# A change to a kernel

A Trainium2 kernel in Tile. Each change is traced through the code before it is run; then its result is given, and at the end why.

## The inputs

From the reference program:

~~~python
D_MODEL = 2048
BATCH = 1
SEQ = 512
DEPTH = 2
HEAD_DIM = 128
ROPE_THETA = 10000.0
NORM_EPS = 1e-6
BLOCK_Q = 128
D_FF = 1536
A_HEADS = 6
A_PATTERNS = ((128, 1), (512, 4), (2048, 16))
B_HEADS = 4
B_Q_LORA = 384
B_KV_LORA = 256
B_NOPE = 64
B_ROPE = 32
B_V = 128
D_MIX_EVEN = A_HEADS * HEAD_DIM + B_HEADS * B_V
EVEN_SPLITS = (A_HEADS * HEAD_DIM, A_HEADS * HEAD_DIM, A_HEADS * HEAD_DIM, B_Q_LORA, B_KV_LORA, B_ROPE)
IN_EVEN = sum(EVEN_SPLITS)
C_WINDOWS = (2, 4, 8, 16)
C_GROUPS = len(C_WINDOWS)
C_GROUP_DIM = 128
C_WIDTH = C_GROUPS * C_GROUP_DIM
D_HEADS = 4
D_MIX_ODD = C_WIDTH + D_HEADS * HEAD_DIM
ODD_SPLITS = (C_WIDTH, D_HEADS * HEAD_DIM, D_HEADS * HEAD_DIM, D_HEADS * HEAD_DIM)
IN_ODD = sum(ODD_SPLITS)
N_EVEN = (DEPTH + 1) // 2
N_ODD = DEPTH // 2
kernel_name = "hybrid_dilated_mla_pool_stickbreak_macaron"
_drawn_inputs = setup_inputs
def setup_inputs(seed: int = 0) -> dict:
    key = jax.random.key(seed)
    ks = jax.random.split(key, 20)
    f32 = jnp.float32
    def nrm(k, shape, fan_in):
        return jax.random.normal(k, shape, f32) * (fan_in ** -0.5)
    def gain(k, shape):
        return 1.0 + 0.02 * jax.random.normal(k, shape, f32)
    x = jax.random.normal(ks[0], (BATCH, SEQ, D_MODEL), f32)
    offsets = jax.random.randint(ks[1], (BATCH, 1), 0, 4096, dtype=jnp.int32)
    positions = (jnp.arange(SEQ, dtype=jnp.int32)[None, :] + offsets).astype(jnp.int32)
    return {
        "x": x,
        "positions": positions,
        "norm_g": gain(ks[2], (DEPTH, 3, D_MODEL)),
        "ffn_w_gate": nrm(ks[3], (DEPTH, 2, D_MODEL, D_FF), D_MODEL),
        "ffn_w_up": nrm(ks[4], (DEPTH, 2, D_MODEL, D_FF), D_MODEL),
        "ffn_w_down": nrm(ks[5], (DEPTH, 2, D_FF, D_MODEL), D_FF),
        "even_w_in": nrm(ks[6], (N_EVEN, D_MODEL, IN_EVEN), D_MODEL),
        "even_q_norm": gain(ks[7], (N_EVEN, B_Q_LORA)),
        "even_w_q_up": nrm(ks[8], (N_EVEN, B_Q_LORA, B_HEADS * (B_NOPE + B_ROPE)), B_Q_LORA),
        "even_kv_norm": gain(ks[9], (N_EVEN, B_KV_LORA)),
        "even_w_kv_up": nrm(ks[10], (N_EVEN, B_KV_LORA, B_HEADS * (B_NOPE + B_V)), B_KV_LORA),
        "even_w_out": nrm(ks[11], (N_EVEN, D_MIX_EVEN, D_MODEL), D_MIX_EVEN),
        "odd_w_in": nrm(ks[12], (N_ODD, D_MODEL, IN_ODD), D_MODEL),
        "odd_pool_w": nrm(ks[13], (N_ODD, C_GROUPS, C_GROUP_DIM, C_GROUP_DIM), C_GROUP_DIM),
        "odd_pool_scale": gain(ks[14], (N_ODD, C_WIDTH)),
        "odd_w_out": nrm(ks[15], (N_ODD, D_MIX_ODD, D_MODEL), D_MIX_ODD),
        "final_norm": gain(ks[16], (D_MODEL,)),
    }
def setup_inputs(seed=0):
    import zlib
    import numpy as np
    out = dict(_drawn_inputs(seed))
    spreads = {}
    factors = {'norm_g': 2.669,
     'even_q_norm': 8.0,
     'even_kv_norm': 8.0,
     'odd_pool_scale': 6.526,
     'final_norm': 2.905}
    for name, (base, spread) in spreads.items():
        noise = np.random.default_rng([zlib.crc32(name.encode()), seed]).standard_normal(out[name].shape)
        drawn = base * np.exp(spread * noise) if base else spread * noise
        out[name] = __import__('jax').numpy.asarray(drawn.astype(out[name].dtype))
    for name, factor in factors.items():
        out[name] = (out[name] * factor).astype(out[name].dtype)
    return out
~~~

## The kernel

This version passes the check below. Parts that the changes do not touch are left out, as marked.

~~~python
from collections import deque
from contextlib import ExitStack
import numpy as np
import concourse.bass as bass
import concourse.tile as tile
from concourse import mybir
from concourse._compat import with_exitstack
F32 = mybir.dt.float32
F32R = mybir.dt.float32r
I32 = mybir.dt.int32
AF = mybir.ActivationFunctionType
ALU = mybir.AluOpType
P = 128
S = 512
DM = 2048
FF = 1536
NK = DM // P
NF = FF // P
NST = S // P
EPS = 1e-6
HD = 128
A_H = 6
B_H = 4
QL = 384
KVL = 256
NOPE = 64
RP = 32
BQK = NOPE + RP
A_PAT = ((128, 1), (512, 4), (2048, 16))
C_WIN = (2, 4, 8, 16)
D_H = 4
NEG = -1.0e30
CLIP = 30.0
NBLK = 76
H = S // 2
HK = NK // 2
UNIT = 512
DOWN = tuple((d, 0, S) for d in range(NK))
PAIRS = tuple(d + e for d in range(HK) for e in (0, HK))
PAIR_DOWN = tuple((d, 0, S) for d in PAIRS)
LAST_DOWN = tuple((d, a, b) for d0, d1, a, b in ((0, NK - 4, 0, S), (NK - 4, NK, 0, H), (NK - 4, NK, H, S))
                  for d in range(d0, d1))
NRAW = 9
WARM = 10
NSPL = 7
OUT_0 = 5
OUT_1 = 3
PASSES = ((0, 0), (0, 1), (1, 0), (1, 1), (2, 0), (2, 1))
FIRST_PASSES = ((0, 0), (1, 0), (0, 1), (2, 0), (1, 1), (2, 1))
FIRST = 5
A_QK = 0
A_V = 2 * A_H * HD
A_CQ = 3 * A_H * HD
A_CKV = A_CQ + QL
A_KR = A_CKV + KVL
def weight_plan():
    return plan_and_uses()[0]
def plan_and_uses():
    plan, sums = [], {}
    def add(name, i, j, k0, k1, cs):
        w = sum(b - a for a, b in cs)
        parts = -(-(k1 - k0) // (512 // w))
        step = -(-(k1 - k0) // parts)
        for k in range(k0, k1, step):
            plan.append((name, i, j, k, min(k + step, k1), cs))
    def cols(name, i, j, k0, k1, c0, c1):
        add(name, i, j, k0, k1, ((c0, c1),))
    def ffn_products(i, j, down, passes=PASSES):
        for u, four in passes:
            c0, c1 = u * UNIT, (u + 1) * UNIT
            block = lambda name, k: cols(name, i, j, k, k + 1, c0, c1)
            for k in range(HK if not four else 0):
                block("ffn_w_up", k)
                block("ffn_w_up", HK + k)
                block("ffn_w_gate", HK + k)
            for k in range(HK if four else 0):
                r = len(plan)
                a22, a21, a11, a12 = r, r + 1, r + 2, r + 3
                block("ffn_w_gate", HK + k)
                block("ffn_w_gate", k)
                block("ffn_w_up", k)
                block("ffn_w_up", HK + k)
                sums[r - 3] = (a22, a21, 1, a22)
                sums[r - 2] = (a21, a11, -1, a21)
                sums[r - 1] = (a11, a22, -1, a11)
                sums[r] = (a12, a12, -1, a11)
        for n in range(0, len(down)):
            d = down[n][0]
            if n % FIRST == 0 and n < FIRST:
                for k0, k1 in ((0, 4), (4, 8), (8, NF)):
                    for e in down[:FIRST]:
                        cols("ffn_w_down", i, j, k0, k1, e[0] * P, e[0] * P + P)
            elif n >= FIRST:
                cols("ffn_w_down", i, j, 0, NF, d * P, d * P + P)
    ffn_products(0, 0, PAIR_DOWN, FIRST_PASSES)
    for half in range(2):
        c0 = A_V + half * 3 * HD
        add("even_w_in", 0, 0, 0, NK, ((c0, c0 + 3 * HD),) + (((A_KR, A_KR + RP),) if half else ()))
        for h in range(3 * half, 3 * half + 3):
            for base in (0, A_H * HD):
                c = base + h * HD
                cols("even_w_in", 0, 0, 0, NK, c, c + HD)
    for t in range((QL + KVL) // P):
        cols("even_w_in", 0, 0, 0, NK, A_CQ + t * P, A_CQ + t * P + P)
    cols("even_w_q_up", 0, 0, 0, 3, 0, B_H * BQK)
    kvh = NOPE + HD
    add("even_w_kv_up", 0, 0, 0, 2, tuple((h * kvh, h * kvh + NOPE) for h in range(B_H)))
    add("even_w_kv_up", 0, 0, 0, 2, tuple((h * kvh + NOPE, (h + 1) * kvh) for h in range(B_H)))
    for ks in ((0, OUT_0), (OUT_0, A_H + B_H)):
        for d in PAIRS:
            cols("even_w_out", 0, 0, *ks, d * P, d * P + P)
    ffn_products(0, 1, PAIR_DOWN)
    ffn_products(1, 0, PAIR_DOWN)
    for g in range(4):
        cols("odd_w_in", 0, 0, 0, NK, g * P, g * P + P)
    vd = 512 + 2 * D_H * HD
    add("odd_w_in", 0, 0, 0, NK, ((vd, vd + D_H * HD),))
    add("odd_pool_w", 0, 0, 0, 4, ((0, P),))
    for h in range(D_H):
        for base in (512, 512 + D_H * HD):
            c = base + h * HD
            cols("odd_w_in", 0, 0, 0, NK, c, c + HD)
    for ks in ((0, OUT_1), (OUT_1, 4 + D_H)):
        for d in PAIRS:
            cols("odd_w_out", 0, 0, *ks, d * P, d * P + P)
    ffn_products(1, 1, LAST_DOWN)
    return plan, sums
def plan_offsets(plan):
    seen, offsets, at = {}, [], 0
    for c in plan:
        n = (c[4] - c[3]) * sum(b - a for a, b in c[5])
        if c not in seen:
            seen[c] = at
            at += P * n
        offsets.append((seen[c], n))
    return offsets, at
def shape_constants():
# ... lines 138 to 140 left out
    mult = np.zeros((P, S), np.int64)
    for w, dil in A_PAT:
        mult += (d >= 0) & (d % dil == 0) & (d <= (w // dil) * dil)
    scale = float(HD) ** -0.5
# ... lines 145 to 155 left out
    row_b = np.tile(inv_b[None, :], (P, 1))
    t = np.arange(16)
    inv_cnt = np.concatenate([1.0 / np.minimum(t + 1, w) for w in C_WIN])
    inv_cnt = np.tile(inv_cnt[None, :], (P, 1))
    small = np.concatenate([ident, mask_d, u_diag, u_all, col_a, sgn, row_b, inv_cnt], axis=1)
    return small.astype(np.float32), bias_a.astype(np.float32), bias_b.astype(np.float32)
NSMALL = 4 * P + 2 + 16 + 64
NGAIN = 6 * NK + NK + QL // P + KVL // P + 4
INV2PI = 1.0 / (2.0 * np.pi)
MAGIC = 1.5 * 2.0 ** 23
# ... lines 166 to 168 left out
PI_LOW = 3.1415925
@with_exitstack
def trunk(ctx: ExitStack, tc: tile.TileContext, xT, pos_row, pos_col, wts, gains, consts, bias_a_in, bias_b_in, outT):
    nc = tc.nc
    plan, sums = plan_and_uses()
    offsets, _ = plan_offsets(plan)
    cpool = ctx.enter_context(tc.tile_pool(name="consts", bufs=1))
    raws = ctx.enter_context(tc.tile_pool(name="raw", bufs=NRAW))
    spl = ctx.enter_context(tc.tile_pool(name="spl", bufs=NSPL))
    bpool = ctx.enter_context(tc.tile_pool(name="blk", bufs=NBLK))
    sm = ctx.enter_context(tc.tile_pool(name="sm", bufs=6))
    psum = ctx.enter_context(tc.tile_pool(name="psum", bufs=8, space=bass.MemoryType.PSUM))
    dram = ctx.enter_context(tc.tile_pool(name="dram", bufs=1, space=bass.MemoryType.DRAM))
    ctx.enter_context(tc.manual_schedule())
    count = [0]
    def nm(s):
        count[0] += 1
        return f"{s}_{count[0]}"
    def blk(s, dt=F32):
        return bpool.tile([P, S], dt, tag="b", name=nm(s))
    def bank(s):
        return psum.tile([P, S], F32, tag="p", name=nm(s))
    def small(s, n=4):
        return sm.tile([P, n], F32, tag=f"s{n}", name=nm(s))
    def f32(ap):
        return ap.bitcast(F32)
    nxt_load, nxt_split, nxt_use = [0], [0], [0]
    raw_t, split_t = {}, {}
    def load_to(i):
        while nxt_load[0] <= min(i, len(plan) - 1):
            j = nxt_load[0]
            off, n = offsets[j]
            t = raws.tile([P, 512], F32, tag="raw", name=f"raw_{j}")
            nc.sync.dma_start(t[:, :n], wts[off:off + P * n].rearrange("(p n) -> p n", p=P))
            raw_t[j] = t
            nxt_load[0] += 1
    def load_free():
        load_to(nxt_split[0] + NRAW - 1)
    def split_to(i):
        while nxt_split[0] <= min(i, len(plan) - 1):
            j = nxt_split[0]
            load_free()
            n = offsets[j][1]
            src = raw_t.pop(j)[:, :n]
            h = spl.tile([P, 512], F32R, tag="wh", name=f"wh_{j}")[:, :n]
            low = spl.tile([P, 512], F32R, tag="wl", name=f"wl_{j}")[:, :n]
            nc.scalar.activation(h, src, AF.Copy)
            nc.vector.tensor_tensor(low, src, f32(h), op=ALU.subtract)
            split_t[j] = (h, low)
            if j in sums:
                to, a, sign, b = (raw_t.get(x, x) for x in sums[j])
                nc.vector.tensor_tensor(to, a, b, op=ALU.add if sign > 0 else ALU.subtract)
            nxt_split[0] += 1
            load_free()
    def ahead():
        split_to(nxt_use[0] + NSPL - 1)
# ... lines 225 to 237 left out
    def mm3(out, ah, al, bh, bl, start, stop):
        nc.tensor.matmul(out, ah, bh, start=start, stop=False)
        nc.tensor.matmul(out, ah, bl, start=False, stop=False)
        nc.tensor.matmul(out, al, bh, start=False, stop=stop)
    def split(src, s, scale=None, cols=None, late=None):
        h, low = blk(s + "h", F32R), blk(s + "l", F32R)
        if cols is not None:
            h, low = h[:, cols], low[:, cols]
        if scale is None:
            nc.scalar.activation(h, src, AF.Copy)
            rest = lambda: nc.vector.tensor_tensor(low, src, f32(h), op=ALU.subtract)
        else:
            nc.scalar.activation(h, src, AF.Copy, scale=scale)
            rest = lambda: nc.vector.scalar_tensor_tensor(low, src, scale, f32(h), op0=ALU.mult, op1=ALU.subtract)
        if late is None:
            rest()
        else:
            late.append(rest)
        return h, low
    side = deque()
    def tick(n=1, done=False):
        if done:
            ahead()
        for _ in range(n):
            if not side:
                return
            g = side.popleft()
            try:
                next(g)
                side.append(g)
            except StopIteration:
                pass
    def finish(g):
        for _ in g:
            pass
    load_to(0)
    cs = cpool.tile([P, NSMALL], F32, tag="cs", name="cs")
    gn = cpool.tile([P, NGAIN], F32, tag="gn", name="gn")
    xs = {}
    nc.scalar.dma_start(gn, gains)
    idle, idle_ps = blk("idle", F32R), bank("idle")
    nc.vector.memset(f32(idle), 0.0)
    for _ in range(WARM):
        nc.tensor.matmul(idle_ps, idle[:, :P], idle, start=True, stop=True)
    del idle, idle_ps
    for k in range(HK):
        for d in (k, HK + k):
            xs[d] = blk(f"x{d}")
            nc.sync.dma_start(xs[d], xT[d * P:(d + 1) * P, :])
        load_to(min(3 * k + 2, NRAW - 1))
    nc.scalar.dma_start(cs, consts)
    ident = cs[:, 0:P]
    mask_d = cs[:, P:2 * P]
    o = 4 * P
    col_a, sgn, row_b, inv_cnt = cs[:, o:o + 1], cs[:, o + 1:o + 2], cs[:, o + 2:o + 18], cs[:, o + 18:o + 82]
    g_norm = lambda i: (lambda k: gn[:, i * NK + k:i * NK + k + 1])
    g_cq = lambda k: gn[:, 7 * NK + k:7 * NK + k + 1]
    g_pool = lambda k: gn[:, 7 * NK + 5 + k:7 * NK + 6 + k]
    ones = cpool.tile([P, 1], F32, tag="ones", name="ones")
    nc.vector.memset(ones, 1.0)
    nhalf = cpool.tile([P, 4], F32, tag="nhalf", name="nhalf")
    nc.vector.memset(nhalf, -0.5)
    hpi = cpool.tile([P, 1], F32, tag="hpi", name="hpi")
    nc.vector.memset(hpi, float(np.pi / 2))
    zero1 = cpool.tile([P, 1], F32, tag="zero1", name="zero1")
    nc.vector.memset(zero1, 0.0)
    ur = cpool.tile([P, 2 * P], F32R, tag="ur", name="ur")
    class Norm:
        def __init__(self, n, cols=slice(0, S), bc=True, sums=1, by_dma=False):
            self.n, self.bc, self.accs, self.sums, self.by_dma = n, bc, [], sums, by_dma
            self.m = cols.stop - cols.start
            self.count = 0
        def add(self, x, last=False):
            sq = blk("sq")[:, :self.m]
            nc.scalar.activation(sq, x, AF.Square)
            acc = self.accs[self.count % self.sums] if len(self.accs) >= self.sums else None
            self.count += 1
            if last or acc is None:
                self.accs.append(sq)
            elif self.by_dma:
                nc.gpsimd.dma_start(acc, sq, accum_op=ALU.add)
            else:
                nc.gpsimd.tensor_tensor(acc, acc, sq, op=ALU.add)
        def stages(self):
            nt = self.m // P
            ps = bank("nps")
            for t in range(nt):
                for i, a in enumerate(self.accs):
                    nc.tensor.matmul(ps[:, t:t + 1], a[:, t * P:(t + 1) * P], ones, start=i == 0,
                                     stop=i == len(self.accs) - 1)
            ms = small("ms")
            nc.vector.tensor_scalar(ms[:, :nt], ps[:, :nt], 1.0 / self.n, EPS, op0=ALU.mult, op1=ALU.add)
            self.r = small("r")
            nc.gpsimd.tensor_tensor(self.r[:, :nt], ms[:, :nt], nhalf[:, :nt], op=ALU.pow)
            yield
            if self.bc:
                pb = bank("npb")
                for t in range(nt):
                    nc.tensor.transpose(pb[:, t * P:(t + 1) * P], self.r[:, t:t + 1].to_broadcast([P, P]), ident)
                self.R = blk("R")[:, :self.m]
                nc.scalar.activation(self.R, pb[:, :self.m], AF.Copy)
# ... lines 339 to 354 left out
    def rope_tables():
        pi = blk("pi", I32)
        nc.scalar.dma_start(pi, bass.AP(tensor=pos_row.tensor, offset=pos_row.offset, ap=[[0, P], [1, S]]))
        pc = sm.tile([P, NST], I32, tag="pc", name="pc", bufs=1)
        nc.scalar.dma_start(pc, pos_col)
        for _ in range(4):
            yield
        ang = blk("ang")
        nc.vector.tensor_copy(ang, pi)
        nc.vector.tensor_scalar(ang, ang, col_a, None, op0=ALU.mult)
        yield
        t = yield from reduced(ang, blk)
        yield
        sin, cos = blk("sin"), blk("cos")
        nc.scalar.activation(sin, ang, AF.Sin, scale=sgn, bias=zero1)
        nc.vector.scalar_tensor_tensor(t, ang, -1.0, ang, op0=ALU.mult, op1=ALU.max)
        nc.scalar.activation(cos, t, AF.Sin, scale=-1.0, bias=hpi)
        rope_a["sin"], rope_a["cos"] = sin, cos
        pf = small("pf")
        nc.vector.tensor_copy(pf, pc)
        ang = sm.tile([P, NST * 16], F32, tag="rb", name="angb", bufs=5)
        for st in range(NST):
            nc.vector.tensor_scalar(ang[:, st * 16:(st + 1) * 16], row_b, pf[:, st:st + 1], None, op0=ALU.mult)
        yield
        t = yield from reduced(ang, lambda s: sm.tile([P, NST * 16], F32, tag="rb", name=nm(s), bufs=5))
        cb = cpool.tile([P, NST, 2, 16], F32, tag="cosb", name="cosb")
        sb = cpool.tile([P, NST, 2, 16], F32, tag="sinb", name="sinb")
        av = ang.rearrange("p (s f) -> p s f", f=16)
        tv = t.rearrange("p (s f) -> p s f", f=16)
        nc.scalar.activation(sb[:, :, 1, :], av, AF.Sin, scale=1.0, bias=zero1)
        nc.scalar.activation(sb[:, :, 0, :], av, AF.Sin, scale=-1.0, bias=zero1)
        nc.vector.scalar_tensor_tensor(t, ang, -1.0, ang, op0=ALU.mult, op1=ALU.max)
        for j in range(2):
            nc.scalar.activation(cb[:, :, j, :], tv, AF.Sin, scale=-1.0, bias=hpi)
        rope_b["cos"], rope_b["sin"] = cb, sb
    def down_half(pd, job, hid, n):
        _, c0, c1 = job
        for k, wh, wl in take("ffn_w_down", n):
            mm3(pd[:, :c1 - c0], wh, wl, hid[k][0][:, c0:c1], hid[k][1][:, c0:c1], k == 0, k == NF - 1)
    def down_done(pd, job, resid_in, sink):
        d, c0, c1 = job
        x = resid_in(d)[:, c0:c1]
        nc.vector.scalar_tensor_tensor(x, pd[:, :c1 - c0], 0.5, x, op0=ALU.mult, op1=ALU.add)
        sink(d, x, slice(c0, c1))
    class Pieces:
        def __init__(self, later):
            self.of, self.work, self.rest, self.later = {}, {}, {}, later
        def add(self, k, b1, b2):
            self.work[k] = self.early(k, b1, b2)
            if k < self.later:
                side.append(self.work[k])
        def early(self, k, b1, b2):
            t12, t3 = blk("t12"), blk("t3")
            lo, hi = slice(0, H), slice(H, S)
            sub = lambda o, a, b: nc.vector.tensor_tensor(o, a, b, op=ALU.subtract)
            sub(t12[:, lo], b1[:, hi], b1[:, lo])
            sub(t3[:, lo], b2[:, hi], b1[:, hi])
            sub(t12[:, hi], b2[:, hi], t12[:, lo])
            sub(b1[:, hi], b2[:, lo], t12[:, hi])
            yield
            h1, l1 = split(b1, "pb")
            h2, l2 = split(b2, "pb")
            self.of[k] = {"B11": (h1[:, lo], l1[:, lo]), "T4": (h1[:, hi], l1[:, hi]), "B21": (h2[:, lo], l2[:, lo]),
                          "B22": (h2[:, hi], l2[:, hi])}
            self.rest[k] = (t12, t3)
        def from_raw(self, k, x1, x2, g1, g2, apart):
            t12, t3 = blk("t12"), blk("t3")
            lo, hi = slice(0, H), slice(H, S)
            sub = lambda o, a, b: nc.vector.tensor_tensor(o, a, b, op=ALU.subtract)
            less = lambda o, b, c: nc.vector.scalar_tensor_tensor(o, b, g2, c, op0=ALU.mult, op1=ALU.subtract)
            b1 = blk("xb")
            h1, l1, h2, l2 = (blk("pb", F32R) for _ in range(4))
            nc.scalar.activation(b1, x1, AF.Copy, scale=g1)
            if apart:
                nc.scalar.activation(h1[:, lo], b1[:, lo], AF.Copy)
            nc.scalar.activation(h2, x2, AF.Copy, scale=g2)
            yield
            if apart:
                sub(l1[:, lo], b1[:, lo], f32(h1[:, lo]))
            less(l2, x2, f32(h2))
            sub(t12[:, lo], b1[:, hi], b1[:, lo])
            less(t12[:, hi], x2[:, hi], t12[:, lo])
            less(t3[:, lo], x2[:, hi], b1[:, hi])
            less(b1[:, hi], x2[:, lo], t12[:, hi])
            yield
            c = hi if apart else slice(0, S)
            nc.scalar.activation(h1[:, c], b1[:, c], AF.Copy)
            yield
            sub(l1[:, c], b1[:, c], f32(h1[:, c]))
            self.of[k] = {"B11": (h1[:, lo], l1[:, lo]), "T4": (h1[:, hi], l1[:, hi]), "B21": (h2[:, lo], l2[:, lo]),
                          "B22": (h2[:, hi], l2[:, hi])}
            self.rest[k] = (t12, t3)
            self.work[k] = ()
        def late(self):
            lo, hi = slice(0, H), slice(H, S)
            for k in range(HK):
                finish(self.work[k])
                t12, t3 = self.rest.pop(k)
                h, low = split(t12, "pt")
                t = blk("pt", F32R)
                nc.scalar.activation(t[:, lo], t3[:, lo], AF.Copy)
                nc.vector.tensor_tensor(t[:, hi], t3[:, lo], f32(t[:, lo]), op=ALU.subtract)
                self.of[k].update({"T1": (h[:, lo], low[:, lo]), "T2": (h[:, hi], low[:, hi]),
                                   "T3": (t[:, lo], t[:, hi])})
                del t12, t3
                yield
        def get(self, k, name, last):
            if k not in self.of:
                finish(self.work[k])
            return self.of[k].pop(name) if last else self.of[k][name]
    def ffn_products(pieces, norm, resid_in, sink, down, passes=PASSES, feed=None, rest=None, beside=()):
        hid = {}
        ng = norm.stages()
        both = range(2)
        late = pieces.late()
        def product(names, piece, ps, k, u):
            for kk, wh, wl in take(names, 1):
                assert kk % HK == k
                sh, sl = pieces.get(k, piece, u == FF // UNIT - 1)
                for a in both:
                    c = slice(a * P, a * P + P)
                    mm3(ps[a], sh[:, c], sl[:, c], wh, wl, k == 0, k == HK - 1)
        def copied(ps):
            out = [blk("s") for _ in both]
            for a in both:
                nc.scalar.activation(out[a], ps[a], AF.Copy)
            return out
        def added(ps, s, into=None):
            out = [blk("s") if into is None else into[a] for a in both]
            for a in both:
                nc.vector.tensor_tensor(out[a], ps[a], s[a], op=ALU.add)
            return out
        def pause(n):
            for _ in range(n):
                yield
        def to_hidden(u, c11, u2, s4, s5, s7, c12):
            add = lambda o, a, b: nc.vector.tensor_tensor(o, a, b, op=ALU.add)
            for a in both:
                add(s7[a], s7[a], u2[a])
                add(s4[a], s4[a], s7[a])
                nc.scalar.activation(s4[a], s4[a], AF.Silu, scale=norm.r[:, a:a + 1])
                yield from pause(3)
                add(s7[a], s7[a], s5[a])
                nc.scalar.activation(s7[a], s7[a], AF.Silu, scale=norm.r[:, 2 + a:3 + a])
                add(c12[a], c12[a], s5[a])
                yield from pause(3)
            u2.clear()
            s5.clear()
            for a in both:
                for o, g, r in ((c11, s4, a), (c12, s7, 2 + a)):
                    nc.vector.scalar_tensor_tensor(o[a], o[a], norm.r[:, r:r + 1], g[a], op0=ALU.mult, op1=ALU.mult)
                yield from pause(3)
            s4.clear()
            s7.clear()
            rows = c11 + c12
            for f in range(UNIT // P):
                pt = bank("ht")
                for b in range(NST):
                    nc.tensor.transpose(pt[:, b * P:b * P + P], rows[b][:, f * P:f * P + P], ident)
                yield
                hid[u * (UNIT // P) + f] = split(pt, "hid")
        def pieces_beside():
            for k in range(HK):
                for e in range(k + 1, min(k + 4, HK)):
                    pieces.get(e, "B11", False)
                yield
                next(late, None)
                yield
                if k > HK // 2:
                    next(ng, None)
                yield
        def then_late():
            for _ in range(HK):
                next(late, None)
                yield
                for _ in range(2):
                    next(rest, None)
                    yield
            finish(rest)
        last = HK - 1
        part, turned = {}, {}
        def three(u, beside):
            p1, p2, p4 = ([bank("pa") for _ in both] for _ in range(3))
            q = part[u] = {}
            for k in range(HK):
                product("ffn_w_up", "B11", p1, k, u)
                if k == last:
                    q["s1"] = copied(p1)
                beside()
                product("ffn_w_up", "B21", p2, k, u)
                if k == last:
                    q["c11"] = added(p2, q["s1"])
                beside()
                product("ffn_w_gate", "T4", p4, k, u)
                if k == last:
                    q["s4"] = copied(p4)
                beside()
        def four(u):
            p5, p7, p6, p3 = ([bank("pb") for _ in both] for _ in range(4))
            q = part.pop(u)
            s1 = q.pop("s1")
            for k in range(HK):
                product("ffn_w_gate", "T1", p5, k, u)
                if k == last:
                    q["s5"] = copied(p5)
                for v in turned:
                    next(turned[v])
                    next(turned[v])
                product("ffn_w_gate", "T3", p7, k, u)
                if k == last:
                    q["s7"] = copied(p7)
                product("ffn_w_up", "T2", p6, k, u)
                if k == last:
                    q["u2"] = added(p6, s1, s1)
                product("ffn_w_up", "B22", p3, k, u)
            q["c12"] = added(p3, q["u2"])
            turned[u] = to_hidden(u, **q)
        made = [pieces_beside()] if feed is None else [feed, then_late()]
        for u, is_four in passes:
            if is_four:
                four(u)
            elif made:
                g = made.pop(0)
                three(u, lambda: next(g, None))
                finish(g)
            else:
                before = min(turned)
                if u == 2:
                    finish(ng)
                side.append(turned[before])
                three(u, tick)
                finish(turned.pop(before))
        pds = [bank("pd") for _ in range(FIRST)]
        for u in range(3):
            for v in [v for v in turned if v <= u]:
                finish(turned.pop(v))
            for pd, job in zip(pds, down):
                down_half(pd, job, hid, UNIT // P)
                if u == 2:
                    down_done(pd, job, resid_in, sink)
                    tick()
                for _ in range(2 if u < 2 else 0):
                    if turned and next(turned[min(turned)], 0) == 0:
                        turned.pop(min(turned))
        side.extend(beside)
        for job in down[FIRST:]:
            pd = bank("pd")
            for n in (8, 4):
                down_half(pd, job, hid, n)
                tick()
            down_done(pd, job, resid_in, sink)
    def make_sink(gain, norm, xg, spill):
        late = []
        def sink(d, x, cols):
            if late:
                late.pop()()
            xg[d] = split(x, "xg", scale=gain(d), late=late)
            if len(xg) == NK:
                late.pop()()
            norm.add(x)
            nc.scalar.dma_start(spill[d], x)
        return sink
    def piece_sink(gain, norm, pieces, spill):
        held, waiting = [], []
        def scaled(d, x):
            b = blk("xb")
            nc.scalar.activation(b, x, AF.Copy, scale=gain(d))
            held.append(b)
            if d >= HK:
                pieces.add(d - HK, *held)
                held.clear()
            norm.add(x)
            nc.scalar.dma_start(spill[d], x)
        def sink(d, x, cols):
            if waiting:
                scaled(*waiting.pop())
            waiting.append((d, x))
            if d == NK - 1:
                scaled(*waiting.pop())
        return sink
    def dram_x(s):
        t = dram.tile([NK, P, S], F32, tag=s, name=s)
        return [t[d] for d in range(NK)]
    QB = {3: (0, 0), 2: (1, 0), 0: (1, 3 * P), 1: (2, 0)}
    KB = {0: (0, 0), 1: (1, 0), 3: (1, 3 * P), 2: (2, 0)}
    WIDTH = (4 * P, 4 * P, 2 * P)
# ... lines 641 to 648 left out
        pt = [blk("pr") for _ in range(3)]
# ... lines 650 to 679 left out
    DB = {0: (0, 0), 1: (1, 0), 3: (1, 3 * P), 2: (2, 0)}
    def stick_head(qk, v, u_diag, u_all, merged, at, slow):
        scale = float(HD) ** -0.5
# ... lines 683 to 742 left out
    def project(name, xg):
        ps = bank("pj")
        for _ in range(2):
            for k, wh, wl in take(name, HK):
                mm3(ps, wh, wl, xg[k][0], xg[k][1], k == 0, k == NK - 1)
            tick()
        return ps
    def project_rows(name, xs_of, n, n_k):
        pss = [bank("pr") for _ in range(NST)]
        for k, wh, wl in take(name, n_k):
            xh, xl = xs_of(k)
            for st in range(NST):
                c = slice(st * P, st * P + P)
                mm3(pss[st][:, :n], xh[:, c], xl[:, c], wh, wl, k == 0, k == n_k - 1)
            if k % 2 or k == n_k - 1:
                tick()
        return pss
    def out_part(name, merged, k0, resid, sink):
        n = len(merged)
        for d in PAIRS:
            x = resid(d)
            po = bank("wo")
            for k, wh, wl in take(name, n):
                mm3(po, wh, wl, *merged[k - k0], k == k0, k == k0 + n - 1)
            tick(done=True)
            nc.vector.tensor_tensor(x, po, x, op=ALU.add)
            sink(d, x, None)
    def reload(spill, order, keep=None):
        order, got = list(dict.fromkeys(order)), {}
        def get(d):
            while len(got) < min(order.index(d) + 3, len(order)):
                e = order[len(got)]
                got[e] = blk("x")
                nc.scalar.dma_start(got[e], spill[e])
            if keep is not None:
                keep[d] = got[d]
            return got[d]
        return get
    def pe_rope(t, st, heads, width):
        v = t.rearrange("p (h f) -> p h f", f=width)[:, :, width - RP:]
        sh = [P, heads, 16]
        c0 = rope_b["cos"][:, st:st + 1, 0, :].to_broadcast(sh)
        c1 = rope_b["cos"][:, st:st + 1, 1, :].to_broadcast(sh)
        s0 = rope_b["sin"][:, st:st + 1, 0, :].to_broadcast(sh)
        s1 = rope_b["sin"][:, st:st + 1, 1, :].to_broadcast(sh)
        a = sm.tile([P, heads, RP], F32, tag=f"ra{heads}", name=nm("ra"), bufs=2)
        b = sm.tile([P, heads, RP], F32, tag=f"rb{heads}", name=nm("rb"), bufs=2)
        nc.gpsimd.tensor_tensor(a[:, :, 0:16], v[:, :, 0:16], c0, op=ALU.mult)
        nc.gpsimd.tensor_tensor(a[:, :, 16:32], v[:, :, 16:32], c1, op=ALU.mult)
        nc.gpsimd.tensor_tensor(b[:, :, 0:16], v[:, :, 16:32], s0, op=ALU.mult)
        nc.gpsimd.tensor_tensor(b[:, :, 16:32], v[:, :, 0:16], s1, op=ALU.mult)
        nc.gpsimd.tensor_tensor(v, a, b, op=ALU.add)
    norm0, in0 = Norm(DM, bc=False, sums=2, by_dma=True), Pieces(0)
    norm1, xg1 = Norm(DM), {}
    spill0 = dram_x("spill0")
    u_diag, u_all = ur[:, 0:P], ur[:, P:2 * P]
    xd = [xT[d * P:(d + 1) * P, :] for d in range(NK)]
    def first_pieces():
        steps = [in0.from_raw(k, xs[k], xs[HK + k], g_norm(0)(k), g_norm(0)(HK + k), k == 0) for k in range(HK)]
        next(steps[0])
        split_to(1)
        for k in range(HK):
            next(steps[k])
            xs[k] = xs[HK + k] = None
            yield
            next(steps[k])
            if k == 0:
                split_to(2)
            yield
            finish(steps[k])
            if k + 1 < HK:
                next(steps[k + 1])
            yield
        nc.scalar.activation(ur, cs[:, 2 * P:4 * P], AF.Copy)
    def first_squares():
        got = {}
        for d in range(NK):
            for e in range(d, min(d + 3, NK)):
                if e not in got:
                    got[e] = blk("xn")
                    nc.gpsimd.dma_start(got[e], xd[e])
            norm0.add(got[d])
            got[d] = None
            yield
    feed = first_pieces()
    split_to(0)
    for _ in range(3):
        next(feed)
    ffn_products(in0, norm0, reload(xd, PAIRS), make_sink(g_norm(1), norm1, xg1, spill0), PAIR_DOWN, FIRST_PASSES, feed,
                 first_squares(), [rope_tables()])
    xg, norm = xg1, norm1
    ng = norm.stages()
    bias_a, bias_b = blk("bias_a"), blk("bias_b")
    nc.scalar.dma_start(bias_a, bias_a_in)
    nc.scalar.dma_start(bias_b, bias_b_in)
    merged_a, merged_b = [], []
    kpe = cpool.tile([P, NST, RP], F32, tag="kpe", name="kpe")
    side.append(ng)
    va = {}
    for half in range(2):
        n = 3 * HD + (RP if half else 0)
        pss = project_rows("even_w_in", lambda k: xg[k], n, NK)
        if half == 0:
            finish(ng)
            cosr, sinr = rope_a["cos"], rope_a["sin"]
            nc.vector.tensor_tensor(cosr, cosr, norm.R, op=ALU.mult)
            nc.vector.tensor_tensor(sinr, sinr, norm.R, op=ALU.mult)
        for st in range(NST):
            va[half, st] = split(pss[st][:, :3 * HD], "va", scale=norm.r[:, st:st + 1], cols=slice(0, 3 * HD))
            if half:
                nc.vector.tensor_scalar(kpe[:, st, :], pss[st][:, 3 * HD:n], norm.r[:, st:st + 1], None, op0=ALU.mult)
                pe_rope(kpe[:, st, :], st, 1, RP)
        for h in range(3 * half, 3 * half + 3):
            got = []
            for _ in range(2):
                ps = project("even_w_in", xg)
                t1, t2 = blk("t1"), blk("t2")
                nc.vector.tensor_tensor(t1, ps, cosr, op=ALU.mult)
                nc.vector.tensor_tensor(t2[0:64, :], ps[64:128, :], sinr[64:128, :], op=ALU.mult)
                nc.vector.tensor_tensor(t2[64:128, :], ps[0:64, :], sinr[0:64, :], op=ALU.mult)
# ... lines 863 to 902 left out
        got = []
# ... lines 904 to 916 left out
    later = deque([mla_head(2), mla_head(3)])
    def next_heads(d, x, cols):
        while later and len(side) < 2:
            side.append(later.popleft())
# ... lines 921 to 931 left out
    xg, norm = xg4, norm4
    ng = norm.stages()
    pooled = []
    def pool_group(g, u):
        w = C_WIN[g]
        cur, step = u, 1
# ... lines 938 to 942 left out
        head = sm.tile([P, 16], F32, tag="ph", name=nm("ph"), bufs=2)
# ... lines 944 to 950 left out
        ps = bank("pj")
# ... lines 952 to 960 left out
        nc.vector.tensor_tensor(u, ps, norm.R, op=ALU.mult)
# ... lines 962 to 967 left out
        ps = bank("mx")
# ... lines 969 to 971 left out
        got = []
        for _ in range(2):
# ... lines 974 to 992 left out
    out3 = outT.rearrange("(d p) s -> p d s", p=P)
    def last(n):
        nr = norms[n]
        yield from nr.stages()
        r2 = nr.R.rearrange("p (o s) -> p o s", o=1).to_broadcast([P, 2, half])
        for q in range(0, NK, 2):
            yield
            x = scaled.pop((n, q))
            eng = nc.gpsimd if n == 0 and (q // 2) % 3 == 1 else nc.vector
            eng.tensor_tensor(x, x, r2, op=ALU.mult)
            nc.sync.dma_start(out3[:, q:q + 2, n * half:(n + 1) * half], x)
    def last_sink(d, x, cols):
        both = cols.stop - cols.start == S
        if both:
# ... lines 1007 to 1023 left out
_W = ("ffn_w_gate", "ffn_w_up", "ffn_w_down", "even_w_in", "even_w_q_up", "even_w_kv_up", "even_w_out", "odd_w_in",
# ... lines 1025 to 1042 left out
def kernel(**inputs):
# ... lines 1044 to 1061 left out
    args = [nc.dram_tensor(n, a.shape, mybir.dt.from_np(a.dtype), kind="ExternalInput").ap() for n, a in arrays.items()]
    out = nc.dram_tensor("outT", (DM, S), F32, kind="ExternalOutput").ap()
# ... lines 1064 to 1066 left out
    got = r.results[0]["outT"]
    return np.ascontiguousarray(got.T).reshape(1, S, DM)
~~~

## The check

Each version is built for the chip and then run in the instruction-level simulator with its race detector on. The run must end, and the outputs must be finite and agree with the reference within bounds. A version can fail by a data race, a semaphore race, a deadlock, NaN or inf, wrong values, a read of memory that it has not written, or a refusal by the build. The simulator fills memory that was never written with NaN and refuses most reads of bytes that still belong to an earlier tile. Tile gives a tile its slot at its first write; tiles of one tag take their slots in the order in which the code first writes them, while other ready work may be reordered; a deadlock over slots is found when the kernel is built. The race detector takes semaphore waits and drains, with what follows from them, as order. Queue order serves between TensorE's matmuls and transposes, except in the row-tile case below; on another engine it does not order a compute instruction's write after an earlier compute instruction's read, whatever the distance. It also counts as data races, when nothing orders them, two engines on one PSUM bank and 32-partition quadrant, reads included; two matmuls from different row tiles of one tiling mode into one bank and quadrant; and two Pool instructions in which different Q7 cores both read or both write the same 16 partitions, the cores being counted from each operand's start partition. A wait on an engine's compute instruction covers its earlier compute instructions. Most reads of SBUF or PSUM bytes last written under another tensor's name are refused, padding included.

## Change 1, to the kernel above

~~~diff
--- before.py
+++ after.py
@@ -46,7 +46,6 @@
 OUT_0 = 5
 OUT_1 = 3
 PASSES = ((0, 0), (0, 1), (1, 0), (1, 1), (2, 0), (2, 1))
-FIRST_PASSES = ((0, 0), (1, 0), (0, 1), (2, 0), (1, 1), (2, 1))
 FIRST = 5
 A_QK = 0
 A_V = 2 * A_H * HD
@@ -65,25 +64,44 @@
             plan.append((name, i, j, k, min(k + step, k1), cs))
     def cols(name, i, j, k0, k1, c0, c1):
         add(name, i, j, k0, k1, ((c0, c1),))
-    def ffn_products(i, j, down, passes=PASSES):
-        for u, four in passes:
-            c0, c1 = u * UNIT, (u + 1) * UNIT
-            block = lambda name, k: cols(name, i, j, k, k + 1, c0, c1)
-            for k in range(HK if not four else 0):
-                block("ffn_w_up", k)
-                block("ffn_w_up", HK + k)
-                block("ffn_w_gate", HK + k)
-            for k in range(HK if four else 0):
+    def ffn_products(i, j, down, first=False):
+        def block(name, k, u):
+            cols(name, i, j, k, k + 1, u * UNIT, (u + 1) * UNIT)
+        def three(u):
+            for k in range(HK):
+                block("ffn_w_up", k, u)
+                block("ffn_w_up", HK + k, u)
+                block("ffn_w_gate", HK + k, u)
+        def four(u):
+            for k in range(HK):
                 r = len(plan)
                 a22, a21, a11, a12 = r, r + 1, r + 2, r + 3
-                block("ffn_w_gate", HK + k)
-                block("ffn_w_gate", k)
-                block("ffn_w_up", k)
-                block("ffn_w_up", HK + k)
+                block("ffn_w_gate", HK + k, u)
+                block("ffn_w_gate", k, u)
+                block("ffn_w_up", k, u)
+                block("ffn_w_up", HK + k, u)
                 sums[r - 3] = (a22, a21, 1, a22)
                 sums[r - 2] = (a21, a11, -1, a21)
                 sums[r - 1] = (a11, a22, -1, a11)
                 sums[r] = (a12, a12, -1, a11)
+        if first:
+            for k in range(HK):
+                for u in (0, 1):
+                    block("ffn_w_up", k, u)
+                    block("ffn_w_up", HK + k, u)
+            for k in range(HK):
+                block("ffn_w_up", k, 2)
+                block("ffn_w_up", HK + k, 2)
+                for u in (0, 1):
+                    block("ffn_w_gate", HK + k, u)
+            four(0)
+            for k in range(HK):
+                block("ffn_w_gate", HK + k, 2)
+            four(1)
+            four(2)
+        else:
+            for u, is_four in PASSES:
+                (four if is_four else three)(u)
         for n in range(0, len(down)):
             d = down[n][0]
             if n % FIRST == 0 and n < FIRST:
@@ -92,7 +110,7 @@
                         cols("ffn_w_down", i, j, k0, k1, e[0] * P, e[0] * P + P)
             elif n >= FIRST:
                 cols("ffn_w_down", i, j, 0, NF, d * P, d * P + P)
-    ffn_products(0, 0, PAIR_DOWN, FIRST_PASSES)
+    ffn_products(0, 0, PAIR_DOWN, True)
     for half in range(2):
         c0 = A_V + half * 3 * HD
         add("even_w_in", 0, 0, 0, NK, ((c0, c0 + 3 * HD),) + (((A_KR, A_KR + RP),) if half else ()))
@@ -284,7 +302,7 @@
         for d in (k, HK + k):
             xs[d] = blk(f"x{d}")
             nc.sync.dma_start(xs[d], xT[d * P:(d + 1) * P, :])
-        load_to(min(3 * k + 2, NRAW - 1))
+        load_to(min(4 * k + 3, NRAW - 1))
     nc.scalar.dma_start(cs, consts)
     ident = cs[:, 0:P]
     mask_d = cs[:, P:2 * P]
@@ -417,52 +435,57 @@
             self.of[k] = {"B11": (h1[:, lo], l1[:, lo]), "T4": (h1[:, hi], l1[:, hi]), "B21": (h2[:, lo], l2[:, lo]),
                           "B22": (h2[:, hi], l2[:, hi])}
             self.rest[k] = (t12, t3)
-        def from_raw(self, k, x1, x2, g1, g2, apart):
-            t12, t3 = blk("t12"), blk("t3")
+        def from_raw(self, k, x1, x2, g1, g2):
             lo, hi = slice(0, H), slice(H, S)
             sub = lambda o, a, b: nc.vector.tensor_tensor(o, a, b, op=ALU.subtract)
-            less = lambda o, b, c: nc.vector.scalar_tensor_tensor(o, b, g2, c, op0=ALU.mult, op1=ALU.subtract)
-            b1 = blk("xb")
-            h1, l1, h2, l2 = (blk("pb", F32R) for _ in range(4))
-            nc.scalar.activation(b1, x1, AF.Copy, scale=g1)
-            if apart:
-                nc.scalar.activation(h1[:, lo], b1[:, lo], AF.Copy)
-            nc.scalar.activation(h2, x2, AF.Copy, scale=g2)
-            yield
-            if apart:
-                sub(l1[:, lo], b1[:, lo], f32(h1[:, lo]))
-            less(l2, x2, f32(h2))
+            less = lambda o, x, g, c: nc.vector.scalar_tensor_tensor(o, x, g, c, op0=ALU.mult, op1=ALU.subtract)
+            copy = lambda o, x, g: nc.scalar.activation(o, x, AF.Copy, scale=g)
+            h, low, b1 = blk("pb", F32R), blk("pb", F32R), blk("xb")
+            copy(h[:, lo], x1[:, lo], g1)
+            copy(h[:, hi], x2[:, lo], g2)
+            copy(b1, x1, g1)
+            yield
+            less(low[:, lo], x1[:, lo], g1, f32(h[:, lo]))
+            less(low[:, hi], x2[:, lo], g2, f32(h[:, hi]))
+            self.of[k] = {"B11": (h[:, lo], low[:, lo]), "B21": (h[:, hi], low[:, hi])}
+            del h, low
+            yield
+            t12, t3 = blk("t12"), blk("t3")
             sub(t12[:, lo], b1[:, hi], b1[:, lo])
-            less(t12[:, hi], x2[:, hi], t12[:, lo])
-            less(t3[:, lo], x2[:, hi], b1[:, hi])
-            less(b1[:, hi], x2[:, lo], t12[:, hi])
-            yield
-            c = hi if apart else slice(0, S)
-            nc.scalar.activation(h1[:, c], b1[:, c], AF.Copy)
-            yield
-            sub(l1[:, c], b1[:, c], f32(h1[:, c]))
-            self.of[k] = {"B11": (h1[:, lo], l1[:, lo]), "T4": (h1[:, hi], l1[:, hi]), "B21": (h2[:, lo], l2[:, lo]),
-                          "B22": (h2[:, hi], l2[:, hi])}
-            self.rest[k] = (t12, t3)
-            self.work[k] = ()
+            less(t12[:, hi], x2[:, hi], g2, t12[:, lo])
+            yield
+            less(t3[:, lo], x2[:, hi], g2, b1[:, hi])
+            less(t3[:, hi], x2[:, lo], g2, t12[:, hi])
+            del b1
+            yield
+            h, low = blk("pb", F32R), blk("pb", F32R)
+            copy(h[:, lo], t3[:, hi], 1.0)
+            copy(h[:, hi], x2[:, hi], g2)
+            yield
+            sub(low[:, lo], t3[:, hi], f32(h[:, lo]))
+            less(low[:, hi], x2[:, hi], g2, f32(h[:, hi]))
+            self.of[k].update({"T4": (h[:, lo], low[:, lo]), "B22": (h[:, hi], low[:, hi])})
+            del h, low, x1, x2
+            yield
+            self.tees(k, t12, t3)
+        def tees(self, k, t12, t3):
+            lo, hi = slice(0, H), slice(H, S)
+            h, low = split(t12, "pt")
+            t = blk("pt", F32R)
+            nc.scalar.activation(t[:, lo], t3[:, lo], AF.Copy)
+            nc.vector.tensor_tensor(t[:, hi], t3[:, lo], f32(t[:, lo]), op=ALU.subtract)
+            self.of[k].update({"T1": (h[:, lo], low[:, lo]), "T2": (h[:, hi], low[:, hi]),
+                               "T3": (t[:, lo], t[:, hi])})
         def late(self):
-            lo, hi = slice(0, H), slice(H, S)
             for k in range(HK):
                 finish(self.work[k])
-                t12, t3 = self.rest.pop(k)
-                h, low = split(t12, "pt")
-                t = blk("pt", F32R)
-                nc.scalar.activation(t[:, lo], t3[:, lo], AF.Copy)
-                nc.vector.tensor_tensor(t[:, hi], t3[:, lo], f32(t[:, lo]), op=ALU.subtract)
-                self.of[k].update({"T1": (h[:, lo], low[:, lo]), "T2": (h[:, hi], low[:, hi]),
-                                   "T3": (t[:, lo], t[:, hi])})
-                del t12, t3
+                self.tees(k, *self.rest.pop(k))
                 yield
         def get(self, k, name, last):
             if k not in self.of:
                 finish(self.work[k])
             return self.of[k].pop(name) if last else self.of[k][name]
-    def ffn_products(pieces, norm, resid_in, sink, down, passes=PASSES, feed=None, rest=None, beside=()):
+    def ffn_products(pieces, norm, resid_in, sink, down, feed=None, beside=()):
         hid = {}
         ng = norm.stages()
         both = range(2)
@@ -523,19 +546,11 @@
                 if k > HK // 2:
                     next(ng, None)
                 yield
-        def then_late():
-            for _ in range(HK):
-                next(late, None)
-                yield
-                for _ in range(2):
-                    next(rest, None)
-                    yield
-            finish(rest)
         last = HK - 1
-        part, turned = {}, {}
+        part, turned = {u: {} for u in range(3)}, {}
         def three(u, beside):
             p1, p2, p4 = ([bank("pa") for _ in both] for _ in range(3))
-            q = part[u] = {}
+            q = part[u]
             for k in range(HK):
                 product("ffn_w_up", "B11", p1, k, u)
                 if k == last:
@@ -549,7 +564,7 @@
                 if k == last:
                     q["s4"] = copied(p4)
                 beside()
-        def four(u):
+        def four(u, steps=2):
             p5, p7, p6, p3 = ([bank("pb") for _ in both] for _ in range(4))
             q = part.pop(u)
             s1 = q.pop("s1")
@@ -558,8 +573,8 @@
                 if k == last:
                     q["s5"] = copied(p5)
                 for v in turned:
-                    next(turned[v])
-                    next(turned[v])
+                    for _ in range(steps):
+                        next(turned[v], None)
                 product("ffn_w_gate", "T3", p7, k, u)
                 if k == last:
                     q["s7"] = copied(p7)
@@ -569,21 +584,56 @@
                 product("ffn_w_up", "B22", p3, k, u)
             q["c12"] = added(p3, q["u2"])
             turned[u] = to_hidden(u, **q)
-        made = [pieces_beside()] if feed is None else [feed, then_late()]
-        for u, is_four in passes:
-            if is_four:
-                four(u)
-            elif made:
-                g = made.pop(0)
-                three(u, lambda: next(g, None))
-                finish(g)
-            else:
-                before = min(turned)
-                if u == 2:
-                    finish(ng)
-                side.append(turned[before])
-                three(u, tick)
-                finish(turned.pop(before))
+        def pair(ps, u, k, beside):
+            product("ffn_w_up", "B11", ps[u, 1], k, u)
+            if k == last:
+                part[u]["s1"] = copied(ps.pop((u, 1)))
+            beside()
+            product("ffn_w_up", "B21", ps[u, 2], k, u)
+            if k == last:
+                part[u]["c11"] = added(ps.pop((u, 2)), part[u]["s1"])
+            beside()
+        def fourth(ps, u, k, beside):
+            product("ffn_w_gate", "T4", ps[u, 4], k, u)
+            if k == last:
+                part[u]["s4"] = copied(ps.pop((u, 4)))
+            beside()
+        if feed is not None:
+            step = lambda: next(feed, None)
+            ps = {(u, p): [bank("pa") for _ in both] for u in (0, 1) for p in (1, 2)}
+            for k in range(HK):
+                for u in (0, 1):
+                    pair(ps, u, k, step)
+            ps = {c: [bank("pa") for _ in both] for c in ((2, 1), (2, 2), (0, 4), (1, 4))}
+            for k in range(HK):
+                pair(ps, 2, k, step)
+                for u in (0, 1):
+                    fourth(ps, u, k, step)
+            finish(feed)
+            four(0)
+            finish(ng)
+            ps = {(2, 4): [bank("pa") for _ in both]}
+            for k in range(HK):
+                fourth(ps, 2, k, lambda: next(turned[0], None))
+            four(1)
+            finish(turned.pop(0))
+            four(2, 1)
+        else:
+            made = [pieces_beside()]
+            for u, is_four in PASSES:
+                if is_four:
+                    four(u)
+                elif made:
+                    g = made.pop(0)
+                    three(u, lambda: next(g, None))
+                    finish(g)
+                else:
+                    before = min(turned)
+                    if u == 2:
+                        finish(ng)
+                    side.append(turned[before])
+                    three(u, tick)
+                    finish(turned.pop(before))
         pds = [bank("pd") for _ in range(FIRST)]
         for u in range(3):
             for v in [v for v in turned if v <= u]:
@@ -593,7 +643,7 @@
                 if u == 2:
                     down_done(pd, job, resid_in, sink)
                     tick()
-                for _ in range(2 if u < 2 else 0):
+                for _ in range((2, 2, 0)[u] if feed is None else (3, 4, 0)[u]):
                     if turned and next(turned[min(turned)], 0) == 0:
                         turned.pop(min(turned))
         side.extend(beside)
@@ -798,38 +848,41 @@
     u_diag, u_all = ur[:, 0:P], ur[:, P:2 * P]
     xd = [xT[d * P:(d + 1) * P, :] for d in range(NK)]
     def first_pieces():
-        steps = [in0.from_raw(k, xs[k], xs[HK + k], g_norm(0)(k), g_norm(0)(HK + k), k == 0) for k in range(HK)]
-        next(steps[0])
+        steps = [in0.from_raw(k, xs[k], xs[HK + k], g_norm(0)(k), g_norm(0)(HK + k)) for k in range(HK)]
+        step = lambda k: next(steps[k], None) if k < HK else None
+        step(0)
         split_to(1)
+        step(0)
+        step(1)
+        yield
         for k in range(HK):
-            next(steps[k])
-            xs[k] = xs[HK + k] = None
-            yield
-            next(steps[k])
-            if k == 0:
-                split_to(2)
-            yield
-            finish(steps[k])
-            if k + 1 < HK:
-                next(steps[k + 1])
+            step(k + 1)
+            yield
+            step(k + 2)
+            step(k)
+            yield
+            step(k)
+            yield
+            norm0.add(xs.pop(k))
+            if k == HK - 1:
+                step(0)
+                step(0)
+            yield
+        for k in range(HK):
+            step(k + 1)
+            yield
+            step(k + 1)
+            yield
+            step(k)
+            yield
+            norm0.add(xs.pop(HK + k))
             yield
         nc.scalar.activation(ur, cs[:, 2 * P:4 * P], AF.Copy)
-    def first_squares():
-        got = {}
-        for d in range(NK):
-            for e in range(d, min(d + 3, NK)):
-                if e not in got:
-                    got[e] = blk("xn")
-                    nc.gpsimd.dma_start(got[e], xd[e])
-            norm0.add(got[d])
-            got[d] = None
-            yield
     feed = first_pieces()
     split_to(0)
-    for _ in range(3):
-        next(feed)
-    ffn_products(in0, norm0, reload(xd, PAIRS), make_sink(g_norm(1), norm1, xg1, spill0), PAIR_DOWN, FIRST_PASSES, feed,
-                 first_squares(), [rope_tables()])
+    next(feed)
+    ffn_products(in0, norm0, reload(xd, PAIRS), make_sink(g_norm(1), norm1, xg1, spill0), PAIR_DOWN, feed,
+                 [rope_tables()])
     xg, norm = xg1, norm1
     ng = norm.stages()
     bias_a, bias_b = blk("bias_a"), blk("bias_b")
~~~

### Trace

1. Hunks in diff order.
- `FIRST_PASSES` is removed, and the plan gains a `first` order for weight blocks (raw, `wh`, `wl` tags).
- `load_to(min(4 * k + 3, NRAW - 1))` changes the early raw loads.
- `from_raw` becomes six yields over "b" blocks. `tees` is factored out of `late`.
- `ffn_products` loses `passes` and `rest`, and `then_late` goes.
- `part` is prefilled. `four` gains `steps` and `next(..., None)`.
- `pair`, `fourth` and a `feed` branch allocate PSUM tag "p" (8 slots).
- The down loop steps `turned` by (3, 4, 0).
- `first_pieces` is rewritten to do the squares from `xs`, and `first_squares` with its GpSimd loads goes.

2. Plan against use. Plan: for each k, for u in (0, 1), up k then up HK+k. The kernel's `pair(ps, u, k, step)` takes B11 then B21 in that nest. Next, per k: up k and HK+k of u=2, then gate HK+k for u=0, 1, as `pair(ps, 2, ...)` then `fourth`. Then `four(0)`, gate of u=2, `four(1)`, `four(2)`. The orders agree, and `kk % HK == k` holds. The `sums` keys r-3..r come from blocks in consecutive positions. At split r-3, `load_free` has loaded up to r+5, so a22..a12 exist in `raw_t`. The keys of consecutive k (r-3..r, then r+1..r+4) do not meet.

3. Are the pieces made before they are read? `from_raw` stages: 1 copies, 2 B11/B21, 3 t12, 4 t3, 5 copies, 6 T4/B22, 7 tees. The opening `next(feed)` runs stages 1 and 2 of k=0 and stage 1 of k=1. Next 2 runs stage 2 of k=1, and each k uses four nexts, so B11 of k=1 is ready before its product. After 1 + 32 nexts, `step(0)` twice has run stages 5 and 6 of k=0, so T4[0] exists when phase two starts. Nexts 34 and 35 run stages 5 and 6 of k=1, ahead of `fourth` at k=1. At k=7, `step(7)` runs the tees, and `finish(feed)` precedes `four(0)`. B11 and B21 are popped at u=2, in phase two, after their u=0 and u=1 uses. No early read here.

4. New operands. `copy(h[:, lo], x1[:, lo], g1)` is ScalarE SBUF to SBUF with a [P, 1] scale. `less` is a VectorE op with one pointer scalar and all operands from partition 0. t3's halves are both written (stage 4) before stage 5 reads `t3[:, hi]` and `tees` reads `t3[:, lo]`. Both halves of each h and low are written before use. The squares read `xs`, written by the input DMAs under the same tiles, and Tile inserts the waits. `norm0` is complete before `finish(ng)`, and `norm.r` is made before the first next of `turned[0]`.

5. "b" slots (76). At the end of phase one: 8 x (the x2 of each k), 16 h/low, 16 t12/t3, and 8 for s1/c11 of u=0, 1, which is 48; with two accumulators, a square and the k=0 second pair it is about 53. In phase two each k takes 2 + 3 and gives back 2 t's, 1 x and 2 first-pair blocks, so the level holds until the sums at `k == last`. Before `four(0)` it is 40 pieces plus 16 sums plus 2 accumulators, 58. During `four(1)`: 40 pieces, 12 of u=1, 6 of u=2, and up to 12 of u=0's rows and hid: 70. That fits.

6. PSUM, phases one and two. `ps` for (u, p) in four pairs is 8 banks; the idle bank is released by then. Phase two takes 8 more, and the copies at `k == last` free the first eight without needing later banks. `four(0)` takes 8 after s1, c11 and s4 copies free the previous ones. The `nps` bank comes in `finish(ng)` after all of `four(0)` was traced. Nothing nests there.

7. PSUM in `fourth` for u=2 and in `four(1)`. Does an "ht" bank fall inside the eight of `four(1)`? Yields of `to_hidden` before the first transpose: two `pause(3)` per a gives 12, then one `pause(3)` per a gives 6, total 18. Next 19 executes `pt = bank("ht")` and its transposes. The old `four` gave exactly 16 nexts, short of 19; transposes in the old code fell in `three(u, tick)` with 6 banks, or beside the 5 `pd` banks.

8. New count for `turned[0]`. `fourth(ps, 2, k, lambda: next(turned[0], None))` gives 8, one per k. Then `four(1)` has `steps=2`: k=0 is nexts 9 and 10, k=4 is 17 and 18, k=5 is 19 and 20. So at k=5 of `four(1)`, just after the T1 product, the first "ht" tile is written. By then p5, p7, p6 and p3 were all first written at k=0: 2 + 2 + 2 + 2 = 8 banks, all of tag "p". Their readers (`copied(p5)`, `copied(p7)`, `added(p6, s1, s1)`, `added(p3, ...)`) come only at or after k=7. The "ht" tile needs a ninth bank.

9. Can anything free one? In code order on TensorE the transposes stand before the k=5 T3 product and everything of k=6 and 7. They wait for a bank, whose release waits for those later matmuls: a cycle. Could ready work pass the blocked transpose? The s5 copies would have to write "b" blocks whose first write comes after that of "hid" (next 20), which itself needs "ht"; so that route is closed by tag order. The `added(p6, s1, s1)` route writes old blocks and would free a bank if all later matmuls were moved ahead. `ctx.enter_context(tc.manual_schedule())` points to the written order being kept, but its exact latitude is not stated. In written order the cycle stands.

10. The remaining places. `four(2, 1)` gives `turned[1]` 8 nexts, below 19. The down loop uses 5 `pd` banks, leaving 3; `turned[1]` gets nexts 9 to 23 in u=0 and ends there, and `turned[2]` is finished at u=2. Other FFN calls use `PASSES` as before, with 16 nexts at most in `four`, or the 6-bank `three`. No further excess.

11. Weighing. Plan order, piece readiness, operands and SBUF slots close. The one fault is the "ht" bank at next 19, at k=5 of `four(1)`, against eight banks held until k=7. It should be met when the build assigns slots, as a deadlock, unless the builder moves the later matmuls past the blocked transposes. The forecast is a deadlock over PSUM slots.

Verdict before the run: it deadlocks (chance of passing: 20 in 100).

### Result

The version deadlocked.

~~~text
DeadlockException: Deadlock detected!
Tile ht_176_2128 (needed by I-2129, InstMatmult from kernel.py::536) is waiting for a slot of tag 'p' of pool 'psum' (bufs=8); all of that tag's slots are held by pb_168_1840, pb_169_1841, pb_170_1842, pb_171_1843, pb_172_1844, pb_173_1845, pb_174_1846, pb_175_1847.
Tile raw_140_2147 (needed by I-2148, InstDMACopy from kernel.py::220) is waiting for a slot of tag 'raw' of pool 'raw' (bufs=9); all of that tag's slots are held by raw_131_2014, raw_132_2029, raw_133_2042, raw_134_2055, raw_135_2068, raw_136_2081, raw_137_2094, raw_138_2107, raw_139_2120.
If the tiles on a line above must be live at the same time, raise bufs= for their tag or give some of them another tag.
  line 1117, in kernel: with tile.TileContext(nc) as tc:
~~~

## Trying a fix

Steps 8 and 9 found this. The tile `ht_176_2128` is the "ht" bank of next 19 at k=5, and `pb_168_1840` to `pb_175_1847` are the eight banks of `four(1)`. The stalled `raw_140_2147` load follows from it. `turned[0]` must get at most 18 nexts before `four(1)` ends.

~~~diff
--- before.py
+++ after.py
@@ -616,5 +616,5 @@
             for k in range(HK):
                 fourth(ps, 2, k, lambda: next(turned[0], None))
-            four(1)
+            four(1, 1)
             finish(turned.pop(0))
             four(2, 1)
~~~

The generator gets 8 nexts beside `fourth` and 8 in `four(1, 1)`, 16 in all, two short of the last yield before "ht". Its transposes then come in `finish(turned.pop(0))`, after all eight banks have their readers. The "b" blocks there are about 40 pieces, 12 of u=1, 6 of u=2, and 12 rows and hid of u=0: 70 of 76. That margin, and faults hidden so far by the build's refusal, are the risk. Chance of passing: 85 in 100.

The patched version passed the check.

The build assigned every slot, and the check found no race or wrong value; the patched version was not run on a chip. The patch cures the fault. The bound of 18 `next` calls before `four(1)` ends is stricter than the fault needs: at `k == last`, `copied(p5)` stands ahead of the loop over `turned`, so an "ht" bank first written there could take a slot of `p5`. No run tested that. The patch gives up the second step of `turned[0]` per k inside `four(1)`, so the four "ht" banks come after that pass. Another place to mend is `finish(turned.pop(0))`, moved ahead of `four(1)`; no run tested that.

## Why change 1 failed

The deciding rule is that tag "p" has eight slots and that `tc.manual_schedule()` keeps TensorE's matmuls and transposes in code order; it comes from the code, the check and the message. A pass that holds all eight until its last k leaves no room for a bank taken midway.

Before the change, `to_hidden` of u=0 reached its transposes in `three(u, tick)`, beside six "pa" banks, or in the `finish` after it.

On a chip. The build stops while the instructions are being ordered, so no program exists and nothing reaches a chip.

The trace in hindsight. Steps 7 and 8 decided it, with the count of yields and the place of the 19th `next`, and both hold.

Step 9 left open whether the builder might move the later matmuls past the blocked transposes, through `added(p6, s1, s1)`; that rested on a guess about the latitude of `tc.manual_schedule()`. The result settles that it did not. The pass of the patched version, with the same plan and pieces, agrees with steps 2 to 4 on plan order and piece readiness, and with step 5 in that the "b" slots suffice. `take` is left out and was not needed.

To carry over. When interleaved generator work is moved beside a phase that holds every PSUM slot of its tag, count the `next` calls up to the generator's first bank allocation, including those spent in the preceding phase, and check that the last reader of at least one of the phase's banks stands ahead of it in the code.
